# A change to a kernel

A Trainium2 kernel in Tile. Each change is traced through the code before it is run; then its result is given, and at the end why.

## The inputs

From the reference program:

~~~python
D_MODEL = 1024
BATCH = 1
SEQ = 1024
DEPTH = 2
CHUNK = 64
Q_BLOCK = 128
A_WIDTH = D_MODEL // 2
CONV_WIDTH = 31
B_WIDTH = D_MODEL // 2
LRU_BLOCKS = 8
LRU_BLOCK_DIM = B_WIDTH // LRU_BLOCKS
LRU_CONV_WIDTH = 4
LRU_C = 8.0
IN_WIDTH = 2 * A_WIDTH + 2 * B_WIDTH
DIFF_HEADS = D_MODEL // 128
DIFF_HEAD_DIM = 64
DIFF_V_DIM = 2 * DIFF_HEAD_DIM
QK_WIDTH = DIFF_HEADS * 2 * DIFF_HEAD_DIM
V_WIDTH = DIFF_HEADS * DIFF_V_DIM
ROPE_THETA = 10000.0
D_FF = ((8 * D_MODEL // 3 + 255) // 256) * 256
LN_EPS = 1e-5
DN_ALPHA = (2 * DEPTH) ** 0.25
DN_BETA = (8 * DEPTH) ** -0.25
N_EVEN = (DEPTH + 1) // 2
N_ODD = DEPTH // 2
NEG_INF = -1e30
DEPTH_2 = 1
N_MLSTM_HEADS = 4
MLSTM_WIDTH = D_MODEL // 2
V_HEAD_DIM = MLSTM_WIDTH // N_MLSTM_HEADS
QK_HEAD_DIM = V_HEAD_DIM // 2
QK_WIDTH_2 = N_MLSTM_HEADS * QK_HEAD_DIM
N_GATES = 4 * N_MLSTM_HEADS
CHUNK_2 = 128
N_FOURIER_GROUPS = 4
FOURIER_WIDTH = D_MODEL - MLSTM_WIDTH
FOURIER_GROUP_DIM = FOURIER_WIDTH // N_FOURIER_GROUPS
def setup_inputs(seed=0):
    out = dict(first_inputs(seed))
    for name, value in second_inputs(seed + 1).items():
        if name != "x":
            out[name + "_2"] = value
    return out
def setup_inputs(seed=0):
    import zlib
    import numpy as np
    out = dict(_drawn_inputs(seed))
    spreads = {}
    factors = {'even_cnorm_b': 3.012, 'even_b_a': 33.071, 'even_b_x': 8.0, 'odd_subln_g': 3.354}
    for name, (base, spread) in spreads.items():
        noise = np.random.default_rng([zlib.crc32(name.encode()), seed]).standard_normal(out[name].shape)
        drawn = base * np.exp(spread * noise) if base else spread * noise
        out[name] = __import__('jax').numpy.asarray(drawn.astype(out[name].dtype))
    for name, factor in factors.items():
        out[name] = (out[name] * factor).astype(out[name].dtype)
    return out
~~~

## The kernel

This version passes the check below. Parts that the changes do not touch are left out, as marked.

~~~python
import math
from contextlib import ExitStack
import numpy as np
import concourse.bass as bass
import concourse.tile as tile
from concourse import mybir
from concourse.masks import make_identity
F32 = mybir.dt.float32
F32R = mybir.dt.float32r
BF16 = mybir.dt.bfloat16
AF = mybir.ActivationFunctionType
ALU = mybir.AluOpType
AX = mybir.AxisListType
P = 128
S = 1024
D = 1024
KT = D // P
NTT = S // P
# ... lines 19 to 22 left out
LAMBDA_INIT = 0.8 - 0.6 * math.exp(-0.3)
NF1 = 2816 // P
NF2 = 4096 // P
NEG = -1.0e30
EARLY = (1, 1, 2, 2)
WD = {4: (0, 1, 1, 1, 1, 0, 0, 0), 6: (0, 1, 1, 1, 1, 1, 1, 0), 8: (1, 1, 1, 1, 1, 1, 1, 1)}
PARTS1 = ((8, "x"), (4, "u"), (4, "x"), (6, "u"))
PARTS2 = ((8, "x"), (6, "u"), (8, "x"), (6, "u"), (4, "x"))
L2 = 2
DV = 1
LEAD = 2
VU = ()
PK = 1
HM, HS, TQ, QO = 0, 2, 4, (0, 0, 0, 0, 0, 1, 1, 2)
LQ, QF = 5, (0, 0, 0, 0, 1, 1, 1, 1)
HT, HN, FT = (7,), (7,), 2
WS = 2
EV, AB = 1, 1
GC, GA = ((1,), (2, 3)), ((), (), (), ((0, 0),), ((1, 0), (0, 1)), ())
W0P, WOP, WQP, WVP = (), (), (), ()
ZU = 2
GR = ((8,), (9,), (10,), (4,), (5,), (6, 7, 11))
SG, SW, SH = 3, 9, 1
# ... lines 46 to 53 stand in the diff
NC1 = 0
EY = 2
W0 = 0
HA = 1
FF = (2, 2, 2, 2, 2, 2, 1, 1, 2, 1, 1, 2, 1, 1, 2, 1)
FW = (0, 0, 0, 0, 0, 0, 1, 1, 1, 1, 1, 1, 1, 1, 0, 0)
FE = (2, 2, 1, 1, 1, 0, 1, 0, 1, 0, 1, 0, 1, 0, 1, 1)
AF0, AS = 8, (0, 0, 0)
ME, MO = (0, 1, 2), (1, 0, 2)
NMV, N2 = 0, 1
LE, LO = 2, 2
LV, LF, TV, TF = 6, 4, 5, 3
COLS = {}
_n = 0
for _name, _w in (
    ("b_in", 16), ("conv_w", 124), ("conv_b", 4), ("cnorm_g", 4), ("cnorm_b", 4),
    ("lconv_w", 16), ("lconv_b", 4), ("b_a", 4), ("b_x", 4), ("lam", 4),
    ("subln_g", 1), ("b_ff1", 32), ("norm_w", 4), ("lqk", 4),
    ("b_ada", 32), ("mix_g0", 8), ("mix_b0", 8), ("ffn_g0", 8), ("ffn_b0", 8), ("mix_g1", 8),
    ("mix_b1", 8),
):
    COLS[_name] = _n
    _n += _w
NCOL = _n
ROWS = ["mix_g0", "mix_b0", "ffn_g0", "ffn_b0", "mix_g1", "mix_b1", "ffn_g1", "ffn_b1",
        "ln1_g", "ln1_b", "ln2_g", "ln2_b", "b_ff2", "b_gate", "c"] + [f"ada{m}" for m in range(6)]
# ... lines 80 to 83 left out
class Feat:
    def __init__(self, net):
        self.net, self.halves = net, [None, None]
    def __getitem__(self, h):
        if self.halves[h] is None:
            self.halves[h] = self.net.x16("xh"), self.net.x16("xl")
# ... lines 90 to 93 left out
class Blocks:
    def __init__(self, net):
        self.net, self.f, self.pairs, self.single = net, {}, {}, {}
    def pair(self, n):
        if n not in self.pairs:
            self.pairs[n] = self.net.x16("bh"), self.net.x16("bl")
        return self.pairs[n]
    def one(self, n):
        if n not in self.single:
            self.single[n] = [[self.net.u("bs", (P, 2, H512), F32R) for _ in range(2)] for _ in range(2)]
# ... lines 104 to 109 left out
    def put_one(self, n, j, src):
        hi, lo = self.one(n)
        for a in range(2):
            self.net.split(hi[a][:, :, blk(j)], lo[a][:, :, blk(j)], src[:, 2 * a:2 * a + 2, :])
    def put(self, i, f):
        self.f[i] = f
        if i < 4:
            hi, lo = self.pair("B")
            self.net.split(hi[:, :, blk(i)], lo[:, :, blk(i)], f)
        else:
            self.put_one("B22", i - 4, f[:, 4:8, :])
    def sums(self, i):
        j, v = i - 4, self.net.nc.vector
        r, l = self.f.pop(i), self.f.pop(j)
        ta, tb = (self.net.u("ts", (P, 2, 4, P)) for _ in range(2))
# ... lines 125 to 130 left out
        self.net.split(hi[:, :, blk(j)], lo[:, :, blk(j)], t8)
        self.put_one("T3", j, tb[:, 0])
        self.put_one("T4", j, tb[:, 1])
class Net:
    def __init__(self, ctx, tc, A):
# ... lines 136 to 139 left out
        self.cst = pool("cst", 1)
# ... lines 141 to 147 left out
        self.dram = pool("dr", 1, space=bass.MemoryType.DRAM)
        nc = self.nc
        self.ident = self.cst.tile([P, P], F32, name="ident")
        make_identity(nc, self.ident)
        self.col = self.cst.tile([P, NCOL], F32, name="col")
        nc.sync.dma_start(self.col, A["cols"])
        self.ones = self.cst.tile([P, P], F32, name="ones")
        nc.gpsimd.memset(self.ones, 1.0)
        self.mhalf = self.cst.tile([P, 8], F32, name="mhalf")
# ... lines 157 to 163 left out
    def u(self, name, shape=(P, D), dt=F32):
        return self.up.tile(list(shape), dt, tag="u", name=self.name(name))
    def x16(self, name, shape=(P, KT, H512), dt=F32R):
# ... lines 167 to 173 left out
    def pb(self, name):
        return self.psb.tile([P, D], F32, tag="b", name=self.name(name))
    def split(self, hi, lo, src, pool=False):
        self.nc.scalar.copy(hi, src)
        (self.nc.gpsimd if pool else self.nc.vector).tensor_sub(lo, src, hi.bitcast(F32))
    def raw(self, src, shape=(P, D)):
        r = self.rp.tile(list(shape), F32, tag="raw", name=self.name("raw"))
        self.nc.sync.dma_start(r, src)
        return r
    def wpair(self, r, shape=(P, D), up=False, pool=False):
# ... lines 184 to 190 left out
    def weight(self, src, shape=(P, KT, P), up=False, pool=False):
        return self.wpair(self.raw(src, shape), shape, up, pool)
# ... lines 193 to 197 left out
    def feat_steps(self, out, w, x, h):
        for k in range(KT):
            self.mm3(out, (w[0][:, k, :], w[1][:, k, :]),
                     (x[h][0][:, k, :], x[h][1][:, k, :]), k == 0, k == KT - 1)
            if k % 2:
                yield
# ... lines 204 to 206 left out
    def gb(self, g, b):
        t = []
        for n in (g, b):
            r = ROWS.index(n)
            t.append(self.u("gb"))
            self.nc.sync.dma_start(t[-1], self.A["rows"][r:r + 1, :].to_broadcast([P, D]))
# ... lines 213 to 217 left out
    def stats(self, t, n):
        nc = self.nc
        parts = (n + H512 - 1) // H512
        st = self.mp.tile([P, parts, 6], F32, tag=f"bn{parts}", name=self.name("st"), bufs=6)
        for j in range(parts):
# ... lines 223 to 231 left out
    def ln_stats(self, t):
        a = self.sums.pop(id(t), None)
        if a is None:
            mv, rs = self.stats(t, D)
# ... lines 236 to 238 left out
        nm, sq, rs = self.small("nm", 1), self.small("sq", 1), self.small("rs", 1)
        (nc.vector if NMV else nc.gpsimd).tensor_scalar(nm, a, -1.0 / D, None, op0=ALU.mult)
        junk = self.mp.tile([P, D], BF16, tag="t512", name=self.name("junk"), bufs=3)
        nc.scalar.activation(junk, t, AF.Square, bias=nm, accum_out=sq)
        self.rsqrt(rs, sq, 1.0 / D, EPS)
        self.moments[id(t)] = nm, rs, -1.0
    def ln_apply(self, t, gb=None, eng=None, out=None, acc=False, on_dve=False):
        nc = self.nc
        o = t if out is None else out
        mu, rs, sign = self.moments.pop(id(t))
        if gb is not None and eng is None:
# ... lines 250 to 252 left out
        elif on_dve:
            nc.vector.tensor_scalar(o, t, mu, rs, op0=ALU.subtract if sign > 0 else ALU.add, op1=ALU.mult)
        else:
            nm = self.small("nm", 1)
            nc.gpsimd.tensor_scalar(nm, mu, -sign, rs, op0=ALU.mult, op1=ALU.mult)
            nc.scalar.activation(o, t, AF.Identity, bias=nm, scale=rs)
            if gb is not None:
                eng[0].tensor_mul(o, o, gb[0])
                eng[1].tensor_add(o, o, gb[1])
    def pipe(self, stages, tiles=range(NTT)):
        n = len(tiles)
        for t in range(n + max(lag for lag, _ in stages)):
            for lag, f in stages:
                if 0 <= t - lag < n:
                    f(tiles[t - lag])
    def to_feat(self, t, i, x, g=None, b=None, nd=4, small=False):
        nc = self.nc
        if small:
            ps = [self.pa("tr") for _ in range(2)]
            pk = [ps[k // 4][:, blk(k % 4)] for k in range(KT)]
        else:
            p = self.pb("tr")
            pk = [p[:, blk(k)] for k in range(KT)]
        for k in range(KT):
            nc.tensor.transpose(pk[k], t[:, blk(k)], self.ident)
        if isinstance(x, Blocks):
            f = self.u("f", (P, KT, P))
            if g is None:
                for a in range(2):
                    src = ps[a] if small else p[:, half(a)]
                    nc.scalar.copy(f[:, 4 * a:4 * a + 4, :], src.rearrange("p (k t) -> p k t", k=4))
        elif g is not None:
            f = self.u("f", (P, KT, P))
        if g is not None:
            for k in range(KT):
# ... lines 288 to 293 left out
        elif not isinstance(x, Blocks):
# ... lines 295 to 300 left out
            f = p.rearrange("p (k t) -> p k t", k=KT)
# ... lines 302 to 306 left out
    def cols(self, name, n=KT):
        k = COLS[name]
        return self.col[:, k:k + n]
    def load_w_out(self, src, k0, pool=()):
        w = self.x16("woh", (P, 4, D)), self.x16("wol", (P, 4, D))
        for k in range(4):
            r = self.raw(src[:, k0 + k, :])
# ... lines 314 to 351 left out
    def mixer_even(self, xr, xn, start):
# ... lines 353 to 356 left out
        for h in range(2):
            r = self.rp.tile([P, KT, P], F32, tag="raw", name=self.name("raw"))
            w0.append([self.wp.tile([P, KT, P], F32R, tag="w", name=self.name("w0")) for _ in range(2)])
            for k in range(0, KT, 2):
# ... lines 361 to 381 left out
        ca = self.cst.tile([P, 8], F32, name="ca")
# ... lines 383 to 395 left out
        def a_proj(c):
# ... lines 397 to 402 left out
            if c > 0:
                proj(4 + c, gate)
                yield
                proj(c, val)
                return
            yield
# ... lines 409 to 452 left out
        def g_steps(cs):
            ws = [self.weight(A["w_in0"][8 + c], pool=8 + c in W0P) for c in cs]
            gs = [self.u("gel") for c in cs]
            for h in range(2):
                for c, w, g in zip(cs, ws, gs):
# ... lines 458 to 465 left out
                    yield
        def run(g):
            for _ in g:
                pass
        run(a_proj(0))
        conv(0, 0)
        for c in range(4):
# ... lines 473 to 478 left out
            run(g)
# ... lines 480 to 525 left out
        done = set()
        def once(f):
            def g(i):
                if (f, i) not in done:
                    done.add((f, i))
# ... lines 531 to 542 left out
        self.pipe(pre + [(2, prod_ab), (2, lambda i: prod_b(i + 4)), (3, norm)], range(4))
# ... lines 544 to 546 left out
        self.pipe(pre + [(0, lambda i: feat(i - 4)), (LE, prod_a), (LE + ME[0], more), (LE + ME[1], more),
                         (LE + ME[2], more), (LE + 1, norm), (LE + 2, feat), (LE + 3, more), (LE + 3, xn.sums)],
                  range(4, 8))
    def mixer_end(self, xr, xn, layer):
        def norm(i):
            self.ln_stats(xr[i])
            self.ln_apply(xr[i], on_dve=True)
            self.spill_x(layer, i, xr[i])
        def feat(i):
            self.to_feat(xr[i], i, xn, self.cols(f"mix_g{layer}"), self.cols(f"mix_b{layer}"), NDB[i], TSM)
# ... lines 557 to 564 left out
    def prepare(self, s0, s1, first=True, rest=True):
        nc, o = self.nc, {}
        shape = (P, KT, P)
# ... lines 568 to 596 left out
        return p
    def corner2(self, o, x, p, finish):
        self.term(p, o["A12"], x, "B21", False, True)
        finish(0, 0, p)
    def product(self, o, x, keep, finish, sum22, early):
        nc = self.nc
        if not early:
            px = self.corner(o, x, keep)
        py = self.pa("wy")
        self.term(py, o["S2"], x, "T2", True, True)
        nc.vector.tensor_add(py, py, keep)
        u2 = self.tmp("u2")
        nc.scalar.copy(u2, py)
        pz = self.pa("wz")
        self.term(pz, o["S1"], x, "T1", True, True)
        p5 = self.tmp("p5")
        nc.scalar.copy(p5, pz)
        nc.vector.tensor_add(pz, pz, u2)
        if not early:
            self.corner2(o, x, px, finish)
        self.term(py, o["S3"], x, "T3", False, True)
        sum22(py, p5)
        self.term(pz, o["S4"], x, "B22", False, True)
# ... lines 620 to 626 stand in the diff
        hd = [self.dram.tile([n, P, S], F32, name=self.name("hd")) for n, _ in parts]
        part_of = lambda f: max(j for j in range(len(parts)) if edges[j] <= f)
        ctx, kept = {}, {}
        def keep(q, m):
            n = q * nm + m
            if n // 2 not in kept:
                kept[n // 2] = self.u("keep", (P, 2, H512))
            return kept[n // 2][:, n % 2, :]
        def dst(q, i, h):
            c = ctx.setdefault(q, {})
            if i not in c:
                c[i] = self.u("g")
            return c[i][:, half(h)]
        def finisher(q, m):
            def finish(i, h, p):
                f, d = 2 * q + i, dst(q, i, h)
                done(m, f, d, p)
                if m == nm - 1:
                    j = part_of(f)
                    nc.sync.dma_start(hd[j][f - edges[j], :, half(h)], d)
            def sum22(py, p5):
                if m == 0:
                    c = dst(q, 1, 1)
# ... lines 650 to 654 left out
        order = [(q, m) for q in range(npair) for m in range(nm)]
        shares, begun, started = iter(EARLY), [], set()
# ... lines 657 to 659 left out
        def start():
            for _ in range(next(shares)):
                q, m = order[len(started)]
                started.add((q, m))
                o = self.prepare(src(2 * q, m), None, rest=False)
# ... lines 665 to 669 left out
        yield start
        def steps(n):
            if side is not None:
                for _ in range(n):
                    next(side, None)
        def prep(n):
            q, m = order[n]
            return self.prepare(src(2 * q, m), src(2 * q + 1, m), first=(q, m) not in started)
        def weights(j):
            n, kind = parts[j]
            out = ws[j] = []
            for f in range(edges[j], edges[j + 1]):
                r = down_weight(f)
                if kind == "u":
                    out.append(self.wpair(r, up=True))
                    yield
                    continue
                if (f - edges[j]) % 2 == 0:
                    t = self.x16("wd", (P, 4, D))
                e = 2 * ((f - edges[j]) % 2)
                self.split(t[:, e, :], t[:, e + 1, :], r)
                out.append((t[:, e, :], t[:, e + 1, :]))
                yield
        ws = {}
        o = prep(0)
        while begun:
            finish_first()
        for n, (q, m) in enumerate(order):
            nxt = prep(n + 1) if n + 1 < len(order) else None
            finish, sum22 = finisher(q, m)
            if nxt is None:
                for _ in weights(0):
                    pass
            self.product(o, x, keep(q, m), finish, sum22, (q, m) in started)
            if m == nm - 1:
                ctx.pop(q)
# ... lines 706 to 712 stand in the diff
                e = min(n, a + 4)
                shape = (P, 2, e - a, P)
                if add_half is None and j == len(parts) - 1:
                    t = self.rp.tile(list(shape), F32R, tag="raw", name=self.name("ht"))
                else:
                    t = self.wp.tile(list(shape), F32R, tag="w", name=self.name("ht"))
                raw = t[:, 1].bitcast(F32)
                nc.sync.dma_start(raw, hd[j][a:e, :, blk(i)].rearrange("f p t -> p f t"))
                self.split(t[:, 0], t[:, 1], raw)
                hs += [(t[:, 0, b, :], t[:, 1, b, :]) for b in range(e - a)]
            return hs
        todo = [(j, i) for j in range(len(parts)) for i in range(NTT)]
        hs = {}
        def ahead(n):
            if n < len(todo) and todo[n] not in hs:
                hs[todo[n]] = tokens(*todo[n])
        def before(j, i):
            n = NTT * j + i
            ahead(n)
            ahead(n + 1)
            if j == 0:
                load(i)
            return hs.pop((j, i)), ws[j]
        for j in range(len(parts) - 1):
            coming = weights(j + 1)
            for i in range(NTT):
                h, w = before(j, i)
                add(i, self.down_tile(i, h, w), j == 0, False)
                for _ in range(WD[parts[j + 1][0]][i]):
                    next(coming, None)
                steps(SDN[j])
            for _ in coming:
                pass
            ws.pop(j)
        last = len(parts) - 1
        if side is not None:
            for _ in side:
                pass
        def down(i):
            h, w = before(last, i)
            if add_half is not None and i in HT:
                for a in range(2):
                    p = self.pa("dn")
                    for j, l in enumerate(h):
                        self.mm3(p, l, [t[:, half(a)] for t in w[j]], j == 0, j == len(h) - 1)
# ... lines 758 to 764 stand in the diff
        wgu, wdn = A[f"w_gu{layer}"], A[f"w_dn{layer}"]
        st = {}
        def done(m, f, d, p):
            if m == 0:
                nc.scalar.activation(d, p, AF.Silu)
            else:
                nc.vector.tensor_mul(d, d, p)
        def load(i):
            if i == 0:
                st["gb"] = self.gb(f"mix_g{layer}", f"mix_b{layer}")
            xr.append(self.u("xr"))
            nc.sync.dma_start(xr[i], self.xs[layer][blk(i), :])
            nc.vector.tensor_mul(xr[i], xr[i], st["gb"][0])
            nc.vector.tensor_add(xr[i], xr[i], st["gb"][1])
        def add(i, p, first, last):
# ... lines 780 to 786 stand in the diff
        self.nc.sync.dma_start(self.xs[layer][blk(i), :], t)
    def tail(self, xr, g, b, after):
        st = {}
        x = Feat(self)
        self.qk0n = 0
        def norm(i):
            self.ln_stats(xr[i])
            self.ln_apply(xr[i], on_dve=True)
        def feat(i):
            if i == 0:
                st["gb"] = self.gb(g, b)
            self.to_feat(xr[i], i, x, self.cols(g), self.cols(b), small=TS0)
            self.nc.vector.tensor_mul(xr[i], xr[i], st["gb"][0])
            self.nc.vector.tensor_add(xr[i], xr[i], st["gb"][1])
        def fill(i):
            for _ in range(QO[i]):
                next(self.qk0)
                self.qk0n += 1
        return [(TV, lambda i: after(i, x)), (TQ, fill), (TF, feat), (1, norm)], x
    def odd_start(self):
        nc, A = self.nc, self.A
        self.spill = self.dram.tile([S, D], F32, name="spill")
        c0 = COLS["lqk"]
# ... lines 810 to 819 left out
        self.nlam = self.cst.tile([P, 1], F32, name="nlam")
# ... lines 821 to 825 left out
    def v_tile(self, x, w, v, i):
        p = self.pa("pv")
        for k in range(KT):
            self.mm3(p[:, :256], x.rows(k, i),
                     (w[k // 4][0][:, k % 4, :], w[k // 4][1][:, k % 4, :]), k == 0, k == KT - 1)
            if k % 4 == 3:
                yield
# ... lines 833 to 844 left out
    def mixer_odd(self, x, xr, xn, start):
        nc, A = self.nc, self.A
        od = self.dram.tile([S, D], F32, name="od")
        qkt, vt, ohs, rope = {}, {}, {}, []
        def qk(hd):
# ... lines 850 to 852 left out
            qkt[hd] = sq, hh, kl
            if hd == 0:
# ... lines 855 to 860 left out
            if hd in (7, HM):
                order.sort(key=lambda e: e[1])
            for which, h in order:
                if which not in ws:
                    ws[which] = self.weight(A["w_qk"][2 * hd + which], pool=which in WQP)
# ... lines 866 to 868 left out
                yield from self.feat_steps(p, w, x, h)
# ... lines 870 to 887 left out
                if hd == 7 and (which, h) == (1, 0):
                    out["w0"] = self.load_w_out(A["w_out1"], 0)
        def vals(pair, part):
            if part == 0:
                vals.w = self.v_weights(pair)
                vt[pair] = [self.u("v", (P, 4, 2 * P)) for _ in range(2)]
            for i in range(4 * part, 4 * part + 4):
                yield from self.v_tile(x, vals.w, vt[pair], i)
        stage = {}
        def scores(hd, i):
            sq, hh, kl = qkt[hd]
# ... lines 899 to 905 left out
            def mm(m):
                if ps[m] is None:
# ... lines 908 to 935 left out
            stage[hd, i] = pm[0], r
        def trans(hd, i):
            pm, r = stage[hd, i]
# ... lines 939 to 947 left out
            stage[hd, i] = ats, r
        def pv(hd, i):
            ats, r = stage.pop((hd, i))
            v = vt[hd // 2]
            vo = P * (hd % 2)
            if i == 0:
                ohs[hd] = self.u("oh", (P, NTT, P))
            oh = ohs[hd]
# ... lines 956 to 959 left out
            sq_ = self.small("junk", P)
            ss = self.small("ss", 1)
            nc.scalar.activation(sq_, po[:, 0:P], AF.Square, scale=r[:, 0:1], accum_out=ss)
            rs = self.small("rs", 1)
            self.rsqrt(rs, ss, 1.0 / P, EPS)
            nc.vector.tensor_scalar(rs, rs, r[:, 0:1], 1.0 - LAMBDA_INIT, op0=ALU.mult, op1=ALU.mult)
            nc.vector.tensor_scalar_mul(oh[:, i, :], po[:, 0:P], rs)
            if i == NTT - 1 and hd < 7:
                nc.sync.dma_start(od[:, hd * P:(hd + 1) * P].rearrange("(i p) d -> p i d", p=P), oh)
        out = {}
        otile = {}
        def heads4(i, h0):
            o = self.u("o", (P, H512))
            n = 4 if h0 == 0 else 3
            nc.sync.dma_start(o[:, 0:n * P], od[blk(i), h0 * P:(h0 + n) * P])
            pt = self.pa("pt")
            for k in range(4):
                nc.tensor.transpose(pt[:, blk(k)], o[:, blk(k)] if k < n else ohs[7][:, i, :], self.ident)
            yh, yl = otile[i] = self.y_tile()
            p3 = pt.rearrange("p (k t) -> p k t", k=4)
            nc.scalar.mul(yh, p3, self.c("subln_g"))
            nc.vector.scalar_tensor_tensor(yl, p3, self.c("subln_g"), yh.bitcast(F32),
# ... lines 982 to 988 stand in the diff
                nc.sync.dma_start(xr[i], spill[blk(i), :])
                for h in range(2):
                    p = self.pa("pw")
                    self.rows_half(p, y, w, h)
                    nc.vector.scalar_tensor_tensor(xr[i][:, half(h)], xr[i][:, half(h)], DN_ALPHA, p,
                                                   op0=ALU.mult, op1=ALU.add)
                    if h == 0 and i < NTT - 1:
                        heads4(i + 1, 0)
                    yield
            out["w"] = self.load_w_out(A["w_out1"], 4)
        def o_prod(i):
            p = self.rows_out(otile.pop(i), out["w"])
            nc.vector.scalar_tensor_tensor(xr[i], xr[i], 1.0, p, op0=ALU.mult, op1=ALU.add,
                                           accum_out=self.sum_of(xr[i]) if SO else None)
        self.qk0 = qk(0)
        yield
# ... lines 1005 to 1011 stand in the diff
                    next(self.qk0)
                    self.qk0n += 1
            else:
                for _ in self.qk0:
                    pass
            scores(*steps[n])
        for _ in self.qk0:
            pass
        last = first4()
        fill = iter(())
        for n, (hd, i) in enumerate(steps):
            if i == 0:
                if hd < 7:
# ... lines 1025 to 1035 stand in the diff
                left = list(shares[hd])
            k = left[i]
            for _ in range((k + 1) // 2):
                next(fill, None)
            trans(hd, i)
            if n + LEAD < len(steps):
                if steps[n + LEAD][1] == 0:
                    assert sum(left[:i]) >= 16
                scores(*steps[n + LEAD])
            for _ in range(k // 2):
                next(fill, None)
            pv(hd, i)
        for _ in last:
            pass
        norm, feat = self.mixer_end(xr, xn, 1)
        more = lambda i: start() if i == NTT - 1 else None
# ... lines 1052 to 1061 stand in the diff
        nc.scalar.activation(ca, ca, AF.Silu)
        def product(m, mc):
            add = 1.0 if m in (1, 2, 4, 5) else 0.0
            if m in (2, 5):
                return lambda: row(m, add, mc)
            j = 8 * (m - (m > 2))
            b0 = COLS["b_ada"] + j
            nc.vector.scalar_tensor_tensor(self.mod[:, j:j + 8], mc, add,
                                           self.col[:, b0:b0 + 8], op0=ALU.add, op1=ALU.add)
        def row(m, add, mc):
            r = self.rp.tile([P, D], F32, tag="raw", name=self.name("raw"))
            k = ROWS.index(f"ada{m}")
            nc.sync.dma_start(r[0:8, 0:P], A["rows"][k, :].rearrange("(j p) -> j p", p=P))
            p = self.pa("pm")
            nc.tensor.transpose(p[0:8, 0:P], mc, self.ident)
# ... lines 1077 to 1088 stand in the diff
                if k in (KA, KB) and todo is not None:
                    todo = todo()
            todo = lambda m=m, mc=mc: product(m, mc)
    def mod_row(self, m):
        r = self.u("mrow")
        self.nc.sync.dma_start(r, self.modd[m:m + 1, :].to_broadcast([P, D]))
        return r
    def b2_tail(self, xr):
        nc, A = self.nc, self.A
        self.spill2 = self.dram.tile([S, D], F32, name="spill2")
        st, x = {}, Feat(self)
        def norm1(i):
            if i == 0:
                st["gb"] = self.gb("ffn_g1", "ffn_b1")
            self.ln_apply(xr[i], st["gb"], acc=True)
            nc.sync.dma_start(self.spill2[blk(i), :], xr[i])
        def norm2(i):
            self.ln_apply(xr[i], on_dve=N2)
        def feat(i):
            if i == 0:
                st["w"] = self.v2_weights(0)
                self.kq = []
                self.v1 = []
# ... lines 1112 to 1116 left out
            self.to_feat(xr[i], i, x, self.mod[:, 8:16], self.mod[:, 0:8], ND2[i], TS)
        def vals(i):
            self.v2_tile(x, st["w"], i, 0)
# ... lines 1120 to 1125 left out
        return [(1, stats), (L2, stats), (LV, vals), (LQ, fill), (LF, feat), (1, norm1), (L2, norm2)], x
    def kq_steps(self, x, t, up=False):
        w = self.weight(self.A["w_in2"][t], up=up)
        self.kq.append(self.u("kq"))
        for h in range(2):
            p = self.pa("pi")
            yield from self.feat_steps(p, w, x, h)
            self.nc.scalar.mul(self.kq[t][:, half(h)], p, 0.125 if t >= 2 else 1.0)
    def v2_weights(self, q):
        src, n, m = (self.A["w_vg2"], 3, 2 * P + 16) if q == 0 else (self.A["w_v2"], 4, 2 * P)
        w = []
        for k in range(0, KT, n):
            e = min(KT, k + n)
            hi, lo = self.weight(src[:, k:e, :], (P, e - k, m), q in VU)
            w += [(hi[:, j, :], lo[:, j, :]) for j in range(e - k)]
        return w
    def v2_tile(self, x, w, i, q):
        p = self.pa("pv")
        n = 2 * P + 16 * (q == 0)
        for k in range(KT):
            self.mm3(p[:, :n], x.rows(k, i), w[k], k == 0, k == KT - 1)
# ... lines 1147 to 1150 left out
        while h < 2:
            n = 4 * i + 2 * q + h
            run = min(2 - h, 7 - n % 7)
# ... lines 1154 to 1157 left out
            self.nc.scalar.copy(self.v1[n // 7][:, n % 7:n % 7 + run, 0:P],
                                p[:, h * P:(h + run) * P].rearrange("p (h d) -> p h d", d=P))
            h += run
    def block2_mix(self, x, xr, xn, start):
        nc, A = self.nc, self.A
        spill, v1 = self.spill2, self.v1
        ogd = self.dram.tile([4, P, S], F32, name="ogd")
        zd = self.dram.tile([4, P, S], F32, name="zd")
# ... lines 1166 to 1190 left out
        for src, dst in ((gf, RF), (gi, RI)):
# ... lines 1192 to 1194 left out
            nc.gpsimd.tensor_copy(f3(zf)[:, :, 0:4], f3(src)[:, :, 0:4])
            nc.gpsimd.tensor_copy(f3(zb)[:, :, 4:8], f3(src)[:, :, 4:8])
# ... lines 1197 to 1222 left out
        for t, src, sign in ((pw, RF, 1.0), (pm, M, -1.0)):
            nc.scalar.mul(t[0:8, :], src[0:8, :], sign)
            nc.vector.scalar_tensor_tensor(t[32:40, :], src[0:8, :], sign, t[0:8, :].bitcast(F32),
# ... lines 1226 to 1238 left out
        def proj_steps(t, evac):
            w = self.weight(A["w_in2"][t])
            for h in range(2):
# ... lines 1242 to 1244 left out
                yield
# ... lines 1246 to 1271 left out
        for src, t in ((ST, TM[0]), (STr, TM[1])):
            p = self.pb("ptm")
            for j in range(8):
                nc.tensor.transpose(p[:, blk(j)], src[:, blk(j)], self.ident)
# ... lines 1276 to 1310 left out
        def states():
            for c in range(7):
                for g in range(4):
# ... lines 1314 to 1330 left out
                    yield
        zs = self.small("zs", 8)
        zk = {}
        def feats():
# ... lines 1335 to 1349 left out
            for group in GR:
                es = [(evz if t < 8 else evo)(t % 4) for t in group]
                w = [self.weight(A["w_in2"][t]) for t in group]
                for h in range(2):
                    for n in range(len(group)):
# ... lines 1355 to 1357 left out
                        yield group is GR[-1] and (n, h) == (len(group) - 1, 0)
        H = {}
        def weights(pr, e, dst):
            es = slice(64 * e, 64 * e + 64)
            for d in range(2):
# ... lines 1363 to 1372 left out
                yield
            for h in range(2):
# ... lines 1375 to 1380 left out
                yield
        def heads(pr, ws):
            by_head(pr)
            hp = H[pr] = [self.u("H", (P, 4, 2 * P)) for _ in range(2)]
            for j in range(8):
                for e in range(2):
# ... lines 1387 to 1406 left out
                    yield
# ... lines 1408 to 1421 left out
        def fourier():
            for q in range(4):
                for a, m in ((0, CC), (1, SS)):
# ... lines 1425 to 1431 left out
                    yield
            acc2 = [self.pb("pf") for _ in range(2)]
            acc = [acc2[g // 2][:, half(g % 2)] for g in range(4)]
            for q in range(4):
                dt = self.weight(A["dft_t"][q], (P, 2, H512))
                for g in range(4):
# ... lines 1438 to 1440 left out
                    yield
# ... lines 1442 to 1450 left out
            for g in range(4):
# ... lines 1452 to 1457 left out
                yield
        yfs, y2s = [], []
        sg, ws = states(), None
        for n, free in enumerate(feats()):
# ... lines 1462 to 1468 left out
            if free:
                for _ in wg:
                    pass
                sc = self.x16("sc", (P, 4, D), F32)
# ... lines 1473 to 1477 left out
                zq = self.x16("zq", (P, 4, D), F32)
# ... lines 1479 to 1482 left out
            elif ws:
# ... lines 1484 to 1488 left out
        uv = [self.x16("uv", (P, 4, D)) for _ in range(2)]
# ... lines 1490 to 1512 left out
        def prod_f(i):
            p, y = self.pb("yo"), ys[i][0]
            ys[i][2] = p
            for h in range(2):
                for k in range(4):
                    self.mm3(p[:, half(h)], (y[0][k], y[1][k]),
                             (w[0][0][:, k, half(h)], w[0][1][:, k, half(h)]), k == 0, False)
                    if k % 2:
                        yield
        wm = []
        def load_m():
            for k in range(4):
                wm.append(self.weight(A["w_out2"][:, k, :], (P, D), k in WP))
        def early():
            for _ in fg:
                yield
# ... lines 1529 to 1531 left out
            yield
            for i in range(EY):
                yield from prod_f(i)
# ... lines 1535 to 1547 left out
        def moments(i):
# ... lines 1549 to 1559 left out
            nm = self.small("nm4", 4)
            nc.vector.scalar_tensor_tensor(nm, m3[:, :, 0], -1.0, rs, op0=ALU.mult, op1=ALU.mult)
            ys[i].append((nm, rs, hh))
            xr.append(self.u("xr"))
            nc.sync.dma_start(xr[i], spill[blk(i), :])
        def prep(i):
            og, (nm, rs, hh) = ys[i][1], ys[i].pop()
            for h in range(4):
                nc.scalar.activation(hh[h], hh[h], AF.Identity, bias=nm[:, h:h + 1], scale=rs[:, h:h + 1])
# ... lines 1569 to 1576 left out
        def prod(i):
            if ys[i][2] is None:
                for _ in prod_f(i):
                    pass
            p, y = ys[i][2], ys.pop(i)[3]
            for h in range(2):
                for k in range(4):
                    self.mm3(p[:, half(h)], (y[0][:, k, :], y[1][:, k, :]),
                             (wm[k][0][:, half(h)], wm[k][1][:, half(h)]), False, k == 3)
            t = self.u("gm")
            nc.vector.tensor_mul(t, p, g1)
            nc.vector.scalar_tensor_tensor(xr[i], xr[i], ALPHA2, t, op0=ALU.mult, op1=ALU.add,
                                           accum_out=self.sum_of(xr[i]) if S2 else None)
        def norm1(i):
            self.ln_apply(xr[i], gb, acc=S3)
            self.spill_x(2, i, xr[i])
        def norm2(i):
            t = self.u("h2")
            self.ln_apply(xr[i], out=t, on_dve=True)
            h2[i] = t
        def feat(i):
            self.to_feat(h2.pop(i), i, xn, self.mod[:, 24:32], self.mod[:, 16:24], NDB[i], TF2)
        def more(i):
            if i == NTT - 1:
                start()
# ... lines 1602 to 1608 stand in the diff
        def done(m, f, d, p):
            nc.scalar.activation(d, p, AF.Relu, bias=self.c("b_ff1", f))
            nc.vector.tensor_mul(d, d, d)
        def down_weight(f):
            if f == 0:
                st["g2"] = self.mod_row(5)
            r = self.raw(A["w_f2"][f])
            nc.vector.tensor_mul(r, r, st["g2"])
            return r
        def load(i):
            if i == 0:
                st["b2"] = self.u("b2")
                r12 = ROWS.index("b_ff2")
                nc.sync.dma_start(st["b2"], A["rows"][r12:r12 + 1, :].to_broadcast([P, D]))
                nc.vector.tensor_mul(st["b2"], st["b2"], st["g2"])
            xr.append(self.u("xr"))
            nc.sync.dma_start(xr[i], self.xs[2][blk(i), :])
        def add(i, p, first, last):
            nc.vector.scalar_tensor_tensor(xr[i], xr[i], ALPHA2 if first else 1.0, p, op0=ALU.mult, op1=ALU.add,
                                           accum_out=self.sum_of(xr[i]) if last and S4 else None)
            if cnt[i] == 1:
                nc.vector.tensor_add(xr[i], xr[i], st["b2"])
            cnt[i] += 1
        def add_half(i, p, cs):
            nc.vector.tensor_add(xr[i][:, cs], xr[i][:, cs], p)
        def parts(i):
            return [half(0), half(1)] if i in HN else [slice(0, D)]
        def norm_a(i):
            if i == 0:
                st["gb"] = self.gb("ln2_g", "ln2_b")
            self.ln_stats(xr[i])
            t, g = xr[i], st["gb"][0]
            mu, _, sign = self.moments[id(t)]
            for c in parts(i):
                nc.vector.scalar_tensor_tensor(t[:, c], t[:, c], mu, g[:, c], op0=ALU.subtract if sign > 0 else ALU.add,
                                               op1=ALU.mult)
        def norm_b(i):
            t, b = xr[i], st["gb"][1]
            rs = self.moments.pop(id(t))[1]
            for c in parts(i):
# ... lines 1649 to 1655 stand in the diff
    out = {}
    x = g["x"][0]
    out["x"] = x
    out["xT"] = f(x.T.reshape(KT, P, 2, H512).transpose(2, 1, 0, 3))
    def tiles(w, n):
        k, m = w.shape
        return f(w.reshape(k // P, P, m // n, n).transpose(2, 1, 0, 3))
    def kmaj(w):
        return f(w.reshape(w.shape[0] // P, P, w.shape[1]).transpose(1, 0, 2))
    out["w_in0"] = tiles(g["even_w_in"][0], P)
    out["w_out0"] = kmaj(g["even_w_out"][0])
    wg = np.zeros((P, 8, P), np.float32)
    for j, n in enumerate(("even_w_a", "even_w_x")):
        for c in range(4):
            wg[0:64, 4 * j + c, 0:64] = g[n][0, 2 * c]
            wg[64:128, 4 * j + c, 64:128] = g[n][0, 2 * c + 1]
    out["w_gates"] = wg
    for l in range(2):
        a, b = tiles(g["ffn_w_gate"][l], P), tiles(g["ffn_w_up"][l], P)
        out[f"w_gu{l}"] = f(np.stack([a, b], axis=2))
        out[f"w_dn{l}"] = f(g["ffn_w_down"][l].reshape(NF1, P, D))
    wq = g["odd_w_qkv"][0]
    q, k = tiles(wq[:, :D], P), tiles(wq[:, D:2 * D], P)
    out["w_qk"] = f(np.stack([q, k], axis=1).reshape(16, P, KT, P))
    out["w_v"] = tiles(wq[:, 2 * D:], 2 * P)
# ... lines 1681 to 1702 left out
    put("b_ada", np.delete(g["b_ada_2"][0].reshape(6, D), (2, 5), 0).reshape(-1))
# ... lines 1704 to 1711 left out
    rows = np.zeros((len(ROWS), D), np.float32)
# ... lines 1713 to 1720 left out
    rows[15:21] = g["b_ada_2"][0].reshape(6, D)
    rows[13, :16] = g["b_gate_2"][0].reshape(4, 4)[[0, 2, 1, 3]].reshape(16)
    out["rows"] = rows
    out["w_ada"] = f(g["w_ada_2"][0].T.reshape(6, KT, P, D))
# ... lines 1725 to 1733 left out
    out["w_f2"] = f(g["w_ff2_2"][0].reshape(NF2, P, D))
# ... lines 1735 to 1740 left out
    sd = np.sin(th * ch * cd) * (cd > 0)
    ss = sc * np.concatenate([-sd, sd], axis=1)
    out["dft_c"] = f(np.stack([cc, ss], axis=1))
    t = np.arange(512, dtype=np.int64)[:, None]
    s_ = np.arange(1, 513, dtype=np.int64)[None, :]
    ang = 2.0 * math.pi * ((t * s_) % S) / S
    ct, st = np.cos(ang), np.sin(ang)
    st[:, 511] = 0.0
    st[0] = (-1.0) ** s_[0]
    out["dft_t"] = f(np.stack([ct, st], axis=1).reshape(4, P, 2, 512))
    a = np.arange(P)
    msk = np.zeros((P, 2, P), np.float32)
    msk[:, 0][a[:, None] > a[None, :]] = NEG
    msk[:, 1][a[:, None] < a[None, :]] = NEG
    out["mask"] = msk
    return out
def build(tc, A, out):
    with ExitStack() as ctx:
        net = Net(ctx, tc, A)
        xr, x = [], Blocks(net)
        stages, xo = net.tail(xr, "ffn_g0", "ffn_b0", net.odd_after(xr))
        run = net.ffn(x, xr, 0, stages)
# ... lines 1763 to 1769 stand in the diff
        for _ in odd:
# ... lines 1771 to 1777 stand in the diff
    import concourse.bacc as bacc
    from concourse.bass_utils import run_bass_kernel_spmd
    nc = bacc.Bacc("TRN2", target_bir_lowering=False, num_devices=1,
                   dynamic_dma_scratch_size=1024)
    arrays = layout(inputs)
    A = {}
    for n, a in arrays.items():
        A[n] = nc.dram_tensor(n, a.shape, mybir.dt.from_np(a.dtype), kind="ExternalInput").ap()
    out = nc.dram_tensor("y", (S, D), F32, kind="ExternalOutput").ap()
    with tile.TileContext(nc) as tc:
        build(tc, A, out)
    r = run_bass_kernel_spmd(nc, [arrays], core_ids=[0])
    return r.results[0]["y"].reshape(1, S, D)
~~~

## The check

Each version is built for the chip and then run in the instruction-level simulator with its race detector on. The run must end, and the outputs must be finite and agree with the reference within bounds. A version can fail by a data race, a semaphore race, a deadlock, NaN or inf, wrong values, a read of memory that it has not written, or a refusal by the build. The simulator fills memory that was never written with NaN and refuses most reads of bytes that still belong to an earlier tile. Tile gives a tile its slot at its first write; tiles of one tag take their slots in the order in which the code first writes them, while other ready work may be reordered; a deadlock over slots is found when the kernel is built.

## Change 1, to the kernel above

~~~diff
--- before.py
+++ after.py
@@ -46,8 +46,9 @@
 WE, WP = 0, (0, 1)
 LM, MF, AF2, TF2 = 5, (3,4,5), (0,1,2), True
 NDB = (4, 4, 4, 4, 2, 2, 2, 2)
-SD, SDN, KA, KB = (0, 1), (3, 1, 1, 0, 0), 1, 3
-FA, FB, FC = (3, 3, 3, 4, 4, 3, 2, 2), (4, 4, 4, 4, 1, 2, 2, 2), (2, 2, 2, 2, 1, 1, 1, 1)
+SD, SDN, KA, KB = (0, 1), (2, 1, 1, 0, 0), 1, 3
+FA, F5 = (3, 3, 3, 4, 4, 3, 2, 2), (2, 2, 3, 3, 3, 3, 2, 1)
+FB, FC = (4, 4, 4, 4, 4, 3, 2, 1), (2, 2, 2, 2, 1, 1, 1, 2)
 ND2 = (2,) * 8
 TS, TS0, TSM, T2 = True, False, True, 3
 SE, SO, S2, S3, S4 = 1, 0, 1, 0, 1
@@ -620,7 +621,7 @@
         finish(0, 1, pz)
         self.term(py, o["A22"], x, "T4", False, True)
         finish(1, 0, py)
-    def run_ffn(self, nf, x, src, nm, done, parts, down_weight, load, add, stages, side=None, add_half=None):
+    def run_ffn(self, nf, x, src, nm, done, parts, down_weight, load, add, stages, side=None, add_half=None, first_down=False):
         nc = self.nc
         npair = nf // 2
         edges = [sum(n for n, _ in parts[:j]) for j in range(len(parts) + 1)]
@@ -706,7 +707,7 @@
             if n % 2:
                 kept.pop(n // 2)
             o = nxt
-            steps(SD[n % 2])
+            steps(SD[n % 2] if add_half is None else 1)
         def tokens(j, i):
             n, hs = parts[j][0], []
             for a in range(0, n, 4):
@@ -758,7 +759,7 @@
                     add_half(i, p, half(a))
                 return
             add(i, self.down_tile(i, h, w), False, True)
-        self.pipe([(0, down)] + stages if side is not None else stages + [(0, down)])
+        self.pipe([(0, down)] + stages if first_down else stages + [(0, down)])
         yield
     def ffn(self, x, xr, layer, stages, side=None):
         nc, A = self.nc, self.A
@@ -780,7 +781,7 @@
             nc.vector.scalar_tensor_tensor(xr[i], xr[i], DN_ALPHA if first else 1.0, p, op0=ALU.mult, op1=ALU.add,
                                            accum_out=self.sum_of(xr[i]) if last else None)
         return self.run_ffn(NF1, x, lambda f, m: wgu[f, :, m], 2, done, PARTS1, lambda f: self.raw(wdn[f]),
-                            load, add, stages, side)
+                            load, add, stages, side, first_down=layer == 1)
     def spill_x(self, layer, i, t):
         if i == 0:
             self.xs[layer] = self.dram.tile([S, D], F32, name=f"xs{layer}")
@@ -982,7 +983,6 @@
                                            op0=ALU.mult, op1=ALU.subtract)
         def first4():
             w = out["w0"]
-            heads4(0, 0)
             for i in range(NTT):
                 y = otile.pop(i)
                 xr.append(self.u("xr"))
@@ -1005,7 +1005,7 @@
         spill, nlam = self.spill, self.nlam
         vt[0] = self.v0
         steps = [(hd, i) for hd in range(8) for i in range(NTT)]
-        shares = [FA] * 6 + [FB, FC]
+        shares = [FA] * 5 + [F5, FB, FC]
         for n in range(LEAD):
             if HM == 0:
                 while self.qk0n < 9 + n * HS:
@@ -1025,11 +1025,14 @@
                     for _ in fill:
                         pass
                 def filler(hd=hd):
+                    if hd == 6:
+                        heads4(0, 0)
+                        yield from vals(3, 1)
                     if hd < 7:
                         yield from qk(hd + 1)
-                    if hd < 6:
+                    if hd < 5:
                         yield from vals(hd // 2 + 1, hd % 2)
-                    else:
+                    elif hd > 5:
                         for _ in last:
                             yield
                 fill = filler()
@@ -1052,10 +1055,8 @@
         sums = lambda i: xn.sums(i) if i >= 4 else None
         self.pipe([(0, lambda i: heads4(i, 4)), (LO + MO[0], more), (LO + 2, feat), (LO + 1, norm), (LO, o_prod),
                    (LO + MO[1], more), (LO + MO[2], more), (LO + 3, more), (LO + 3, sums)])
-    def ada(self):
+    def ada(self, ms):
         nc, A = self.nc, self.A
-        self.mod = self.cst.tile([P, 32], F32, name="mod")
-        self.modd = self.dram.tile([6, D], F32, name="modd")
         ca = self.u("cact")
         k = ROWS.index("c")
         nc.sync.dma_start(ca, A["rows"][k:k + 1, :].to_broadcast([P, D]))
@@ -1077,12 +1078,12 @@
             nc.vector.scalar_tensor_tensor(r[0:8, 0:P], p[0:8, 0:P], add, r[0:8, 0:P], op0=ALU.add, op1=ALU.add)
             nc.sync.dma_start(self.modd[m, :].rearrange("(j p) -> j p", p=P), r[0:8, 0:P])
         todo = None
-        for m in range(7):
-            if m < 6:
+        for m in (*ms, None):
+            if m is not None:
                 mc = self.small("mc", 8)
-            for k in range(KT if m < 6 else KB + 1):
+            for k in range(KB + 1 if m is None else KT):
                 yield
-                if m < 6:
+                if m is not None:
                     r = self.raw(A["w_ada"][m, k])
                     nc.vector.scalar_tensor_tensor(r, r, 1.0, ca, op0=ALU.mult, op1=ALU.mult,
                                                    accum_out=mc[:, k:k + 1])
@@ -1602,7 +1603,7 @@
         stats = lambda i: self.ln_stats(xr[i])
         self.pipe([(3, stats), (4, stats), (1, prep), (3, norm1), (4, norm2), (2, prod)] + [(m, more) for m in MF]
                   + [(LM, feat), (0, moments), (LM + 1, more), (LM + 1, lambda i: xn.sums(i) if i >= 4 else None)])
-    def block2_ff(self, x, xr, out):
+    def block2_ff(self, x, xr, out, side):
         nc, A = self.nc, self.A
         st = {}
         cnt = [0] * NTT
@@ -1649,7 +1650,7 @@
                 nc.vector.scalar_tensor_tensor(t[:, c], t[:, c], rs, b[:, c], op0=ALU.mult, op1=ALU.add)
                 nc.sync.dma_start(out[blk(i), c], t[:, c])
         return self.run_ffn(NF2, x, lambda f, m: A["w_f1"][f], 1, done, PARTS2, down_weight, load, add,
-                            [(FT, norm_b), (1, norm_a)], add_half=add_half)
+                            [(FT, norm_b), (1, norm_a)], side, add_half=add_half)
 def layout(inp):
     f = lambda a: np.ascontiguousarray(np.asarray(a, dtype=np.float32))
     g = {k: f(v) for k, v in inp.items()}
@@ -1763,7 +1764,9 @@
         net.mixer_even([], x, next(run))
         xr, x = [], Blocks(net)
         stages, x2 = net.b2_tail(xr)
-        run1 = net.ffn(x, xr, 1, stages, net.ada())
+        net.mod = net.cst.tile([P, 32], F32, name="mod")
+        net.modd = net.dram.tile([6, D], F32, name="modd")
+        run1 = net.ffn(x, xr, 1, stages, net.ada(range(5)))
         odd = net.mixer_odd(xo, [], x, next(run1))
         next(odd)
         next(run)
@@ -1771,7 +1774,7 @@
             pass
         next(run1)
         xr, x = [], Blocks(net)
-        run = net.block2_ff(x, xr, out)
+        run = net.block2_ff(x, xr, out, net.ada((5,)))
         net.block2_mix(x2, [], x, next(run))
         next(run)
 def kernel(**inputs):
~~~

### Trace

1. The hunks, in order.
   - Constants: `SDN[0]` goes from 3 to 2, `F5` is new, `FB` and `FC` change.
   - `run_ffn` gains `first_down`. The per-product step count becomes 1 when `add_half` is given. The last `pipe` order is selected by `first_down`, and layer 1 passes True.
   - `first4` loses `heads4(0, 0)`.
   - `shares` becomes `[FA] * 5 + [F5, FB, FC]`.
   - `filler` runs `heads4(0, 0)` and `vals(3, 1)` at the start of head 6, and head 5 has no `vals`.
   - `ada` takes a list of rows. `mod` and `modd` are now made in `build`.
   - `block2_ff` gets `ada((5,))` as its side generator.
   - Buffers touched include tags `u`, `raw`, small `mc`, the `y_tile` pair, PSUM from `pa`, DRAM `modd` and `od`.

2. Pipe order. Before, `side is not None` meant layer 1 only. Now `first_down=layer == 1` gives the same choice: layer 0 and the second block keep `stages + [(0, down)]`. Closed, although the second block now has a side.

3. First generator, `ada(range(5))`. Each row has 8 yields, and the `None` trip has `KB + 1` = 4, so there are 44 yields and 45 calls to finish.
   - Layer 1 has 22 products. `SD` gives 11 calls. The down parts give 8·2 + 8·1 + 8·1 = 32. The total is 43.
   - Is anything left undone before `feat` in `b2_tail` reads `self.mod[:, 8:16]`? The loop `for _ in side: pass` stands before the last pipe, so the two remaining calls happen there.
   - Row 4's columns are handled at `k` = 1 of the `None` trip, because `if k in (KA, KB) and todo is not None` lies outside the row guard. Rows 0 to 4 are complete, row 2 in `modd` included.

4. Second generator, `ada((5,))`. Who writes `modd[5]` before `st["g2"] = self.mod_row(5)`?
   - Call 1 loads `ca` and stops at `k` = 0. Calls 2 to 9 do `k` = 0 to 7, and call 9 then sets `todo` and enters the `None` trip. Call 10 finishes `k` = 0. Call 11 does `k` = 1: `product(5, mc)` returns the row lambda. Call 12 finishes `k` = 2. Call 13 does `k` = 3: `row` runs and issues the DMA into `modd[5]`.
   - `NF2` = 32 gives 16 pairs with `nm` = 1, so `order` has 16 entries. `steps(1)` follows each product.
   - `weights(0)` runs at `n` = 15, after 15 calls. 13 is within 15, so the write precedes the read in code, and Tile adds the wait on the DRAM tile.

5. `mod`, `modd` and `ca`. The two tiles are made before either generator is first advanced, since a generator body runs only on `next`. `ca` is now made twice from tag `u`, and its second lifetime runs from product 0 to about product 8.
   - Could it starve the `u` slots? The products of layer 1 hold the same `Blocks` tiles (4 each for B22, T3, T4), `keep` and `g`, and there `ca` is live too. Its release needs `raw` loads and VectorE multiplies.
   - `g2`, `b2` and the `xr` tiles come after `ca` has had its last read. No cycle appears.
   - The operands of `row` keep their engines: a TensorE transpose into PSUM, a VectorE op with one PSUM tensor input, then a DMA from SBUF. The Trainium skill allows VectorE one PSUM tensor input and gives DMA no PSUM route, and both are respected.

6. `heads4(0, 0)` moved. It reads `od[blk(0), 0:512]`, heads 0 to 3. Those are stored by `pv(hd, 7)` for `hd` < 4, before head 6 begins. It sets `otile[0]`. The first `otile.pop(0)` is in `first4`, which is advanced by `for _ in last` in the fillers of heads 6 and 7 and after the loop, all after `heads4` in code. `out["w0"]` is set inside `qk(7)`, also ahead of `first4`. Closed.

7. The `y_tile` pair is now held through `vals(3, 1)` and `qk(7)`. Could it block slots? Its tag is in left-out lines. `vals.w` is drained before `qk(7)` asks for weights, and previously it was held across `qk(6)`. The pinned set includes the pair, and first `vals.w`, then the q and k weights of `qk(7)`. The printed lines show no cycle.

8. `vals(3, 1)` against `pv(6, i)`. Part 0 was made at head 4 and drained at head 5's start. `v_tile` yields twice, so four tiles make 8 yields, and tile 7 is evacuated on call 9.
   - `FB` = (4, 4, 4, 4, 4, 3, 2, 1): 4 calls come before `pv(6, 0)`, 8 before `pv(6, 1)`, 12 before `pv(6, 2)`.
   - All of V is written from `pv(6, 2)` on. `pv(6, 0)` and `pv(6, 1)` need only tiles 0 and 1 if the attention is causal. The loop bounds are in left-out lines 956 to 959, so that much rests on the causal form.

9. `qk(7)` against `scores(7, 0)`, issued at head 6, `i` = 6.
   - The assert: `sum(FB[:6])` = 23, at least 16. It also holds for `F5`, 2 + 2 + 3 + 3 + 3 + 3 = 16, and for `FA`, 20.
   - Calls before it: 23 + 1 = 24. Yields needed: 8 from `vals` and 16 from `feat_steps`. Call 24 therefore stops at the last yield, and the evacuation of the last (which, half) has not been issued.
   - Is that evacuation read? For head 7 `order.sort(key=lambda e: e[1])` puts both half 0 entries first, so the missing one belongs to half 1, tokens 512 and up. `scores(7, 0)` concerns query tile 0 and, causally, key tile 0, both in half 0.
   - Call 25 comes right after it and issues the evacuation, before `scores(7, 1)`. This closes on the same causal condition.

10. Is `qk(7)` exhausted before its filler is replaced at head 7? Head 6 makes 26 calls and 25 suffice, so the last call is already in `first4`. Dropping the old filler does not close `last`, because it is iterated with `for`, not delegated. `for _ in last` after the loop finishes the remainder.

11. Head 5: 16 + 1 = 17 calls come before `scores(6, 0)`, enough for 16 yields and the final evacuation of `qk(6)`. The filler's `vals` now ends at `hd` < 5, so pair 3 is written once per part.

12. Weighing. Every new read has an earlier writer in code. The riskiest is head 7's first `scores`, one call short of the end of `qk(7)`, closed by the sort that puts half 0 first. Next is `modd[5]`, closed by 13 calls within 15. What remains is slot pressure in left-out pools. The forecast is a pass.

Verdict before the run: it passes the check (chance of passing: 82 in 100).

### Result

The version passed the check. It also gave the right result on a Trainium2 chip.

## Why change 1 passed

A near version produced NaN or inf:

~~~text
NonfiniteError: modd_2731 has 131072 nan elements, 100%
~~~

From that version to this one:

~~~diff
--- before.py
+++ after.py
@@ -708,5 +708,5 @@
                 kept.pop(n // 2)
             o = nxt
-            steps(SD[n % 2])
+            steps(SD[n % 2] if add_half is None else 1)
         def tokens(j, i):
             n, hs = parts[j][0], []
~~~

The easiest place to break is row 5 of `modd`. It is now produced by the side generator `net.ada((5,))` during the second block's products. It is read by `st["g2"] = self.mod_row(5)` in `down_weight(0)`, which `weights(0)` reaches when `nxt is None`, before the last product.

By the code, call 1 stops at the first `yield`, calls 2 to 9 do the eight `k` trips, and calls 10 to 13 do the four `None` trips. At `k` = `KA` = 1 (call 11) `todo` becomes the `row` lambda. At `k` = `KB` = 3 (call 13) `row` issues the DMA into `modd`. So 13 calls must come before `weights(0)`. With 16 products, `steps(... if add_half is None else 1)` has made 15 by then.

The near version kept `steps(SD[n % 2])` with `SD` = (0, 1). Only the odd `n` from 1 to 13 count, which is 7 calls, and `row` had not been issued. Tile orders a read after a write that precedes it in the code, and here none did, so the broadcast read took unwritten DRAM. Its message, `modd_2731 has 131072 nan elements, 100%`, fits: 128 partitions times 1024 is 131072, one row broadcast to `[P, D]`. The rule comes from the code and the check's NaN fill. In the kernel before the change, one generator made all six rows and was drained in layer 1.

The trace in hindsight. The forecast was right. Step 4 decided it: 13 calls needed, 15 made, recounted and correct. Step 12 ranked this second, behind head 7's first `scores`, though the near version shows that it is where one line decides. The counts in steps 3, 8, 9 and 11 (45 and 43 calls, 9, 24, 17) also hold. Step 7's "previously it was held across `qk(6)`" is incomplete: `vals.w` from head 4 is still held across `qk(6)`, since `vals(3, 1)` now runs in head 6. Steps 8 and 9 rested on left-out lines and assumed causal bounds, and steps 5 and 7 left slot pressure open. The pass shows that this version built and gave right values, without confirming the assumed bounds.

To carry over. When a producer moves into a side generator advanced a step at a time, count the calls up to its last write and the calls made before the first read in code order; a drain placed after that read does not help.
